# A change to a kernel

A Trainium2 kernel in Tile. Each change is traced through the code before it is run; then its result is given, and at the end why.

## The inputs

From the reference program:

~~~python
D_MODEL = 1024
BATCH = 1
SEQ = 256
DEPTH = 1
MOBA_HEADS = 8
MOBA_HEAD_DIM = 64
MOBA_WIDTH = MOBA_HEADS * MOBA_HEAD_DIM
MOBA_BLOCK = 256
MOBA_TOPK = 3
MOBA_Q_CHUNK = 16
ROPE_THETA = 10000.0
GLA_HEADS = 4
GLA_DK = D_MODEL // 4
GLA_DV = D_MODEL // 2
GLA_HEAD_K = GLA_DK // GLA_HEADS
GLA_HEAD_V = GLA_DV // GLA_HEADS
GLA_GATE_RANK = 16
GLA_GATE_NORM = 16.0
GLA_CHUNK = 64
N_BRANCH = 2
RMS_EPS = 1e-6
NEG_INF = -1e30
IN_SPLITS = (
    MOBA_WIDTH, MOBA_WIDTH, MOBA_WIDTH, MOBA_WIDTH,
    GLA_DK, GLA_DK, GLA_DV, GLA_DV,
    GLA_GATE_RANK,
    D_MODEL, D_MODEL,
)
N_IN = sum(IN_SPLITS)
kernel_name = "hybrid_moba_gla_gated_merge"
_drawn_inputs = setup_inputs
def setup_inputs(seed: int = 0) -> dict:
    key = jax.random.key(seed)
    ks = jax.random.split(key, 11)
    nrm = jax.random.normal
    return {
        "x": nrm(ks[0], (BATCH, SEQ, D_MODEL), jnp.float32),
        "norm_in_g": 1.0 + 0.01 * nrm(ks[1], (DEPTH, D_MODEL), jnp.float32),
        "w_in": nrm(ks[2], (DEPTH, D_MODEL, N_IN), jnp.float32) * D_MODEL ** -0.5,
        "b_merge": 0.01 * nrm(ks[3], (DEPTH, N_BRANCH, D_MODEL), jnp.float32),
        "w_gla_fg2": nrm(ks[4], (DEPTH, GLA_GATE_RANK, GLA_DK), jnp.float32) * GLA_GATE_RANK ** -0.5,
        "b_gla_fg": 0.1 * nrm(ks[5], (DEPTH, GLA_DK), jnp.float32),
        "gla_norm_g": 1.0 + 0.01 * nrm(ks[6], (DEPTH, GLA_HEAD_V), jnp.float32),
        "w_proj_a": nrm(ks[7], (DEPTH, MOBA_WIDTH, D_MODEL), jnp.float32) * MOBA_WIDTH ** -0.5,
        "w_proj_b": nrm(ks[8], (DEPTH, GLA_DV, D_MODEL), jnp.float32) * GLA_DV ** -0.5,
        "w_out": nrm(ks[9], (DEPTH, D_MODEL, D_MODEL), jnp.float32) * D_MODEL ** -0.5,
        "norm_f_g": 1.0 + 0.01 * nrm(ks[10], (D_MODEL,), jnp.float32),
    }
def setup_inputs(seed=0):
    import zlib
    import numpy as np
    out = dict(_drawn_inputs(seed))
    spreads = {}
    factors = {'norm_in_g': 8.0,
     'b_merge': 43.487,
     'b_gla_fg': 4.095,
     'gla_norm_g': 60.027,
     'norm_f_g': 34.052}
    for name, (base, spread) in spreads.items():
        noise = np.random.default_rng([zlib.crc32(name.encode()), seed]).standard_normal(out[name].shape)
        drawn = base * np.exp(spread * noise) if base else spread * noise
        out[name] = __import__('jax').numpy.asarray(drawn.astype(out[name].dtype))
    for name, factor in factors.items():
        out[name] = (out[name] * factor).astype(out[name].dtype)
    return out
~~~

## The kernel

This version passes the check below. Lines that stand in the diff are not repeated here, as marked.

~~~python
from contextlib import ExitStack
import numpy as np
import concourse.bass as bass
import concourse.tile as tile
from concourse import mybir
from concourse.masks import make_identity
# ... lines 7 to 12 stand in the diff
AX = mybir.AxisListType
PSUM = bass.MemoryType.PSUM
P = 128
S = 256
NT = S // P
D = 1024
KD = D // P
H = 8
DH = 64
HP = H // 2
GH = 4
GDV = 128
CH = 64
NC = S // CH
LEVELS = (32, 16, 8, 4, 2, 1)
NL = len(LEVELS)
EPS = 1e-6
NEG = -1e30
C_MQ, C_MK, C_MV, C_MG = 0, 512, 1024, 1536
C_GQ, C_GV, C_GG, C_FG, C_GA, C_GB = 2048, 2560, 3072, 3584, 3600, 4624
RANK = 16
def constants():
    half = DH // 2
    inv = (1.0 / (10000.0 ** (np.arange(half, dtype=np.float32) / np.float32(half)))).astype(np.float32)
    ang = np.arange(S, dtype=np.float32)[:, None] * inv[None, :]
    cos, sin = np.cos(ang).astype(np.float32), np.sin(ang).astype(np.float32)
    rope = np.concatenate([cos, cos, -sin, sin], axis=1)
    i = np.arange(P)
    causal = np.zeros((P, 2 * P), np.float32)
    causal[:, P:] = np.where(i[None, :] <= i[:, None], 0.0, NEG)
    t = np.arange(CH)
    w = np.zeros((CH, NL + 2, CH), np.float32)
    masks = np.zeros((CH, NL + 1, CH), np.int32)
    for n, step in enumerate(LEVELS):
        ref = (t // (2 * step)) * 2 * step + step - 1
        upper = t % (2 * step) >= step
        q = (t[:, None] > ref[None, :]) & (t[:, None] <= t[None, :])
        k = (t[:, None] > t[None, :]) & (t[:, None] <= ref[None, :])
        w[:, n] = np.where(upper[None, :], q, k)
        same = (t[:, None] // (2 * step)) == (t[None, :] // (2 * step))
        masks[:, n] = same & ~upper[:, None] & upper[None, :]
    w[:, NL] = t[:, None] <= t[None, :]
    w[:, NL + 1] = t[:, None] > t[None, :]
    masks[:, NL] = np.eye(CH)
    w = w.reshape(CH, -1)
    masks = masks.reshape(CH, -1)
    return {
        "rope": rope,
        "causal": causal,
        "sums": np.concatenate([w, w]),
        "masks": np.concatenate([masks, masks]),
    }
@with_exitstack
def layer(ctx, tc, x, norm_in_g, w_in, b_merge, w_fg2, b_fg, gla_g, w_pa, w_pb, w_out, norm_f_g,
# ... lines 67 to 212 stand in the diff
    KS = one.tile([P, 2, NC, CH], F32, name="KS")
    QP = one.tile([P, 2, NC, CH], F32, name="QP")
    K128 = one.tile([P, 2, P], F32, name="K128")
    Q128 = one.tile([P, 2, P], F32, name="Q128")
# ... lines 217 to 231 stand in the diff
        a = work.tile([P, NT, 256], F32, name="fa", tag="t512", bufs=4)
        g = work.tile([P, NT, 256], F32, name="fgg", tag="t512", bufs=4)
        nc.vector.tensor_scalar(g, fg, 0.0, None, op0=OP.min)
        nc.vector.scalar_tensor_tensor(a, g, 2.0, fg, op0=OP.mult, op1=OP.subtract)
        nc.scalar.activation(a, a, AF.Exp)
# ... lines 237 to 278 stand in the diff
            for l in ls:
                for g, (t, ct) in enumerate(order):
# ... lines 281 to 292 stand in the diff
                yield 1
        ready.add("levels")
# ... lines 295 to 316 stand in the diff
                    mm(oo, AT2[:, h % 2, h // 2, :], vals["GV"][:, 0, h * P:(h + 1) * P], start=True, stop=False)
                mm(oo, ATf[:, h % 2, t * 2 + h // 2, :], vals["GV"][:, t, h * P:(h + 1) * P], start=(t == 0), stop=True)
            sq = work.tile([P, 512], F32, name="sq", tag="t512", bufs=4)
            s4 = work.tile([P, 4], F32, name="s4")
            ob = work.tile([P, 512], F32, name="ob")
            nc.scalar.activation(sq, o, AF.Square)
            nc.vector.tensor_reduce(s4, sq.rearrange("p (h e) -> p h e", h=GH), axis=AX.X, op=OP.add)
            nc.vector.tensor_scalar(s4, s4, 1.0 / GDV, EPS, op0=OP.mult, op1=OP.add)
            nc.gpsimd.tensor_tensor(s4, s4, mhalf, op=OP.pow)
            for h in range(GH):
# ... lines 327 to 434 stand in the diff
            for t in range(NT):
                b = work.tile([P, 512], F32, name="rotb", tag="t512", bufs=4)
# ... lines 437 to 572 stand in the diff
            out_mm(t, n, 1)
            ns = slice(n * 512, (n + 1) * 512)
            nc.vector.tensor_add(y[:, t, ns], po[t, n], xt[:, t, ns])
            nc.scalar.activation(junk[:, ns], y[:, t, ns], AF.Square, accum_out=fss[:, t, n:n + 1])
        nc.vector.tensor_add(frs[:, t:t + 1], fss[:, t, 0:1], fss[:, t, 1:2])
        nc.vector.tensor_scalar(frs[:, t:t + 1], frs[:, t:t + 1], 1.0 / D, EPS, op0=OP.mult, op1=OP.add)
        nc.gpsimd.tensor_tensor(frs[:, t:t + 1], frs[:, t:t + 1], mhalf[:, :1], op=OP.pow)
        for n in range(2):
            ns = slice(n * 512, (n + 1) * 512)
            nc.vector.scalar_tensor_tensor(y[:, t, ns], y[:, t, ns], frs[:, t:t + 1], nfb[:, ns],
                                           op0=OP.mult, op1=OP.mult)
            nc.sync.dma_start(out[t * P:(t + 1) * P, ns], y[:, t, ns])
_INS = ["x", "norm_in_g", "w_in", "b_merge", "w_gla_fg2", "b_gla_fg", "gla_norm_g", "w_proj_a", "w_proj_b",
        "w_out", "norm_f_g"]
_ROWS = ("b_gla_fg", "gla_norm_g", "norm_f_g")
def kernel(**inputs):
    import concourse.bacc as _bacc
    from concourse.bass_utils import run_bass_kernel_spmd as _run
    nc = _bacc.Bacc("TRN2", target_bir_lowering=False, num_devices=1)
    arrays, args = {}, []
    def given(name, a):
        arrays[f"in_{name}_dram"] = a
        args.append(nc.dram_tensor(f"in_{name}_dram", a.shape, mybir.dt.from_np(a.dtype), kind="ExternalInput").ap())
    for name in _INS:
        a = np.ascontiguousarray(inputs[name])
        if name == "norm_f_g":
            a = a[None]
        elif name not in _ROWS:
            a = a[0]
        given(name, np.ascontiguousarray(a))
    for name, a in constants().items():
        given(name, np.ascontiguousarray(a))
    args.append(nc.dram_tensor("out_0_dram", (S, D), F32, kind="ExternalOutput").ap())
    with tile.TileContext(nc) as tc:
        layer(tc, *args)
    r = _run(nc, [arrays], core_ids=[0])
    return r.results[0]["out_0_dram"].reshape(1, S, D)
~~~

## The check

Each version is built for the chip and then run in the instruction-level simulator with its race detector on. The run must end, and the outputs must be finite and agree with the reference within bounds. A version can fail by a data race, a semaphore race, a deadlock, NaN or inf, wrong values, a read of memory that it has not written, or a refusal by the build. The simulator fills memory that was never written with NaN and refuses most reads of bytes that still belong to an earlier tile. Tile gives a tile its slot at its first write; tiles of one tag take their slots in the order in which the code first writes them, while other ready work may be reordered; a deadlock over slots is found when the kernel is built. The race detector takes semaphore waits and drains, with what follows from them, as order. Queue order serves between TensorE's matmuls and transposes, except in the row-tile case below; on another engine it does not order a compute instruction's write after an earlier compute instruction's read, whatever the distance. It also counts as data races, when nothing orders them, two engines on one PSUM bank and 32-partition quadrant, reads included; two matmuls from different row tiles of one tiling mode into one bank and quadrant; and two Pool instructions in which different Q7 cores both read or both write the same 16 partitions, the cores being counted from each operand's start partition. A wait on an engine's compute instruction covers its earlier compute instructions. Most reads of SBUF or PSUM bytes last written under another tensor's name are refused, padding included.

## Change 1, to the kernel above

~~~diff
--- before.py
+++ after.py
@@ -7,6 +7,7 @@
 from concourse._compat import with_exitstack
 F32 = mybir.dt.float32
 F32R = mybir.dt.float32r
+BF16 = mybir.dt.bfloat16
 I32 = mybir.dt.int32
 AF = mybir.ActivationFunctionType
 OP = mybir.AluOpType
@@ -67,146 +68,176 @@
           rope, causal, sums, masks, out):
     nc = tc.nc
     one = ctx.enter_context(tc.tile_pool(name="one", bufs=1))
-    ring = ctx.enter_context(tc.tile_pool(name="ring", bufs=3))
+    ring = ctx.enter_context(tc.tile_pool(name="ring", bufs=4))
     work = ctx.enter_context(tc.tile_pool(name="work", bufs=2))
     psum = ctx.enter_context(tc.tile_pool(name="psum", bufs=4, space=PSUM))
     ctx.enter_context(tc.manual_schedule())
-    mm = nc.tensor.matmul
+    clock = [0.0]
+    def mm(out, lhsT, rhs, start, stop):
+        nc.tensor.matmul(out, lhsT, rhs, start=start, stop=stop)
+        n = out.free_size() / 2400
+        clock[0] += n if rhs.dtype == F32R else 4 * n
+    def transpose(out, in_, identity):
+        nc.tensor.transpose(out, in_, identity)
+        clock[0] += 0.11
     def f32(ap):
         return ap.bitcast(F32)
-    def acc(name):
-        return psum.tile([P, 512], F32, name=name, tag="acc")
+    def flat(ap):
+        return ap.rearrange("p a b -> p (a b)")
+    def bank(name, tag="acc", bufs=4):
+        return psum.tile([P, 512], F32, name=name, tag=tag, bufs=bufs)
     def small(name):
-        return psum.tile([P, 512], F32, name=name, tag="small")
+        return bank(name, "small", 3)
+    chunks = []
+    groups = []
+    def group(kind, name, src, c0, n, nk, step=2):
+        ids = []
+        if kind == "F":
+            parts = [(c0 + p, 256, k0, 4) for p in range(0, n, 256) for k0 in range(0, nk, 4)]
+        else:
+            parts = [(c0, n, k0, step) for k0 in range(0, nk, step)]
+        for c, w, k0, k in parts:
+            ids.append(len(chunks))
+            chunks.append(dict(src=src, c0=c, n=w, k0=k0, nk=k))
+        groups.append(dict(kind=kind, name=name, ids=ids, nk=nk))
+    group("K", "mg", w_in, C_MG, 512, KD, 1)
+    group("G", "gg", w_in, C_GG, 528, KD)
+    group("F", "gqk", w_in, C_GQ, 512, KD)
+    group("T", "mq", w_in, C_MQ, 512, KD)
+    group("T", "mk", w_in, C_MK, 512, KD)
+    group("T", "mv", w_in, C_MV, 512, KD)
+    group("T", "gv", w_in, C_GV, 512, KD)
+    for n, c in (("ga", C_GA), ("gb", C_GB)):
+        for h in range(2):
+            group("F", f"{n}{h}", w_in, c + h * 512, 512, KD)
+    for h in range(2):
+        group("F", f"pa{h}", w_pa, h * 512, 512, 4)
+        group("F", f"pb{h}", w_pb, h * 512, 512, 4)
+    for h in range(2):
+        group("O", f"o{h}", w_out, h * 512, 512, KD)
+    WMAX = 1056
+    loaded = [0]
+    done = [0]
+    def load_to(n):
+        while loaded[0] < min(len(chunks), n):
+            c = chunks[loaded[0]]
+            size = c["nk"] * c["n"]
+            raw = ring.tile([P, WMAX], F32, name="raw", bufs=6)
+            c["raw"] = raw[:, :size]
+            nc.sync.dma_start(
+                c["raw"].rearrange("p (k n) -> p k n", n=c["n"]),
+                c["src"][c["k0"] * P:(c["k0"] + c["nk"]) * P, c["c0"]:c["c0"] + c["n"]].rearrange(
+                    "(k p) n -> p k n", p=P),
+            )
+            loaded[0] += 1
+    def split_to(n):
+        while done[0] < min(len(chunks), n):
+            c = chunks[done[0]]
+            size = c["nk"] * c["n"]
+            hi = ring.tile([P, WMAX], F32R, name="hi", bufs=4)
+            lo = ring.tile([P, WMAX], F32R, name="lo", bufs=4)
+            nc.scalar.copy(hi[:, :size], c["raw"])
+            nc.vector.tensor_sub(lo[:, :size], c["raw"], f32(hi[:, :size]))
+            c["hi"] = hi[:, :size].rearrange("p (k n) -> p k n", n=c["n"])
+            c["lo"] = lo[:, :size].rearrange("p (k n) -> p k n", n=c["n"])
+            done[0] += 1
+    def prefetch(i):
+        load_to(i + 5)
+        split_to(i + 3)
     xt = one.tile([P, NT, D], F32, name="xt")
-    for t in range(NT):
-        nc.sync.dma_start(xt[:, t, :], x[t * P:(t + 1) * P, :])
+    xr = x.rearrange("(t p) d -> p t d", p=P)
     vrow = one.tile([32, P], F32, name="vrow")
     nc.scalar.dma_start(vrow[0:8, :], norm_in_g.rearrange("(k p) -> k p", p=P))
+    nc.sync.dma_start(xt[:, :, :512], xr[:, :, :512])
     nc.scalar.dma_start(vrow[8:24, :], b_merge.rearrange("n (k p) -> (n k) p", p=P))
-    ident = one.tile([P, P], F32, name="ident")
-    make_identity(nc, ident)
-    mhalf = one.tile([P, 4], F32, name="mhalf")
-    nc.gpsimd.memset(mhalf, -0.5)
-    chunks = []
-    def chunk(src, c0, n, k0, nk, loads=None):
-        chunks.append(dict(src=src, c0=c0, n=n, k0=k0, nk=nk))
-        return len(chunks) - 1
-    groups = []
-    def group(kind, name, src, c0, n, nk, pieces, by="k"):
-        ids = []
-        if by == "k":
-            step = nk // pieces
-            for p in range(pieces):
-                ids.append(chunk(src, c0, n, p * step, step))
-        else:
-            for p in range(n // 256):
-                for k0 in range(0, nk, 4):
-                    ids.append(chunk(src, c0 + p * 256, 256, k0, 4))
-        groups.append(dict(kind=kind, name=name, ids=ids, nk=nk, n=n))
-    group("T", "gg", w_in, C_GG, 528, KD, 4)
-    group("F", "mg", w_in, C_MG, 512, KD, 4, "n")
-    group("T", "mq", w_in, C_MQ, 512, KD, 4)
-    group("T", "mk", w_in, C_MK, 512, KD, 4)
-    group("F", "gqk", w_in, C_GQ, 512, KD, 4, "n")
-    group("T", "mv", w_in, C_MV, 512, KD, 4)
-    group("T", "gv", w_in, C_GV, 512, KD, 4)
-    for n, c in (("ga", C_GA), ("gb", C_GB)):
-        for h in range(2):
-            group("F", f"{n}{h}", w_in, c + h * 512, 512, KD, 4, "n")
-    for h in range(2):
-        group("F", f"pa{h}", w_pa, h * 512, 512, 4, 2, "n")
-        group("F", f"pb{h}", w_pb, h * 512, 512, 4, 2, "n")
-    for h in range(2):
-        group("O", f"o{h}", w_out, h * 512, 512, KD, 4)
-    WMAX = 1056
-    def load(i):
-        c = chunks[i]
-        size = c["nk"] * c["n"]
-        raw = ring.tile([P, WMAX], F32, name="raw", bufs=6)
-        c["raw"] = raw[:, :size]
-        nc.sync.dma_start(
-            raw[:, :size].rearrange("p (k n) -> p k n", n=c["n"]),
-            c["src"][c["k0"] * P:(c["k0"] + c["nk"]) * P, c["c0"]:c["c0"] + c["n"]].rearrange(
-                "(k p) n -> p k n", p=P),
-        )
-    def split(i):
-        c = chunks[i]
-        size = c["nk"] * c["n"]
-        hi = ring.tile([P, WMAX], F32R, name="hi", bufs=4)
-        lo = ring.tile([P, WMAX], F32R, name="lo", bufs=4)
-        nc.scalar.copy(hi[:, :size], c["raw"])
-        nc.vector.tensor_sub(lo[:, :size], c["raw"], f32(hi[:, :size]))
-        c["hi"] = hi[:, :size].rearrange("p (k n) -> p k n", n=c["n"])
-        c["lo"] = lo[:, :size].rearrange("p (k n) -> p k n", n=c["n"])
-    loaded = [0]
-    done = [0]
-    def prefetch(i, ahead_load, ahead_split):
-        while loaded[0] < min(len(chunks), i + 1 + ahead_load):
-            load(loaded[0])
-            loaded[0] += 1
-        while done[0] < min(len(chunks), i + 1 + ahead_split):
-            split(done[0])
-            done[0] += 1
-    for i in range(4):
-        load(i)
-    loaded[0] = 4
+    load_to(2)
+    nc.sync.dma_start(xt[:, :, 512:], xr[:, :, 512:])
+    load_to(6)
     ropet = one.tile([P, NT, 4, 32], F32, name="ropet")
     causalt = one.tile([P, 2 * P], F32, name="causalt")
-    sumsf = one.tile([P, 512], F32, name="sumsf")
+    sumsf = work.tile([P, 512], F32, name="sumsf", tag="t512", bufs=4)
     masksb = one.tile([P, NL + 1, CH], I32, name="masksb")
     fgw = one.tile([32, 256], F32, name="fgw")
     ggb = one.tile([P, GDV], F32, name="ggb")
     nfb = one.tile([P, D], F32, name="nfb")
-    nc.scalar.dma_start(fgw[0:RANK, :], w_fg2)
-    nc.scalar.dma_start(fgw[RANK:RANK + 1, :], b_fg)
-    nc.scalar.dma_start(sumsf, sums)
-    nc.scalar.dma_start(ggb, gla_g.to_broadcast([P, GDV]))
-    nc.scalar.dma_start(ropet.rearrange("p t a b -> p t (a b)"), rope.rearrange("(t p) c -> p t c", p=P))
-    nc.scalar.dma_start(causalt, causal)
-    nc.scalar.dma_start(masksb.rearrange("p a b -> p (a b)"), masks)
-    nc.scalar.dma_start(nfb, norm_f_g.to_broadcast([P, D]))
-    ss = one.tile([P, NT], F32, name="ss")
-    rs = one.tile([P, NT], F32, name="rs")
-    xs = one.tile([P, NT, D], F32, name="xs", tag="m0")
+    small_loads = [
+        (ropet.rearrange("p t a b -> p t (a b)"), rope.rearrange("(t p) c -> p t c", p=P)),
+        (ggb, gla_g.to_broadcast([P, GDV])),
+        (fgw[0:RANK, :], w_fg2),
+        (fgw[RANK:RANK + 1, :], b_fg),
+        (sumsf, sums),
+        (flat(masksb), masks),
+        (causalt, causal),
+        (nfb, norm_f_g.to_broadcast([P, D])),
+    ]
+    zero = one.tile([P, 512], BF16, name="zero")
+    nc.vector.memset(zero, 0.0)
+    ones = one.tile([P, P], F32, name="ones")
+    nc.vector.memset(ones, 1.0)
+    mhalf = one.tile([P, 4], F32, name="mhalf")
+    nc.vector.memset(mhalf, -0.5)
+    start = one.tile([P, 1], F32, name="start")
+    nc.scalar.activation(start, mhalf[:, :1], AF.Sigmoid)
+    ident = one.tile([P, P], F32, name="ident")
+    make_identity(nc, ident)
+    idle = small("idle")
+    for _ in range(8):
+        nc.tensor.matmul(idle, zero[:, :P], zero, start=True, stop=True)
     xh = one.tile([P, KD, S], F32R, name="xh", tag="xh")
     xl = one.tile([P, KD, S], F32R, name="xl", tag="xl")
     vecs = one.tile([P, 24], F32, name="vecs")
-    vp = acc("vp")
-    nc.tensor.transpose(vp[:, :24], vrow[:24, :], ident[:24, :24])
+    vp = bank("vp")
+    transpose(vp[:, :24], vrow[:24, :], ident[:24, :24])
     nc.vector.tensor_copy(vecs, vp[:, :24])
-    xp = [small(f"xp{k}") for k in range(4)]
-    for t in range(NT):
-        nc.scalar.activation(xs[:, t, :], xt[:, t, :], AF.Square, accum_out=ss[:, t:t + 1])
-        nc.vector.tensor_scalar(rs[:, t:t + 1], ss[:, t:t + 1], 1.0 / D, EPS, op0=OP.mult, op1=OP.add)
-        nc.gpsimd.tensor_tensor(rs[:, t:t + 1], rs[:, t:t + 1], mhalf[:, :1], op=OP.pow)
-        nc.vector.tensor_scalar(xs[:, t, :], xt[:, t, :], rs[:, t:t + 1], None, op0=OP.mult)
-        for k in range(KD):
-            nc.tensor.transpose(xp[k // 2][:, (k % 2) * S + t * P:(k % 2) * S + t * P + P],
-                                xs[:, t, k * P:(k + 1) * P], ident)
-    for k in range(KD):
-        src = xp[k // 2][:, (k % 2) * S:(k % 2) * S + S]
-        nc.scalar.activation(xh[:, k, :], src, AF.Copy, scale=vecs[:, k:k + 1])
-        nc.vector.scalar_tensor_tensor(xl[:, k, :], src, vecs[:, k:k + 1], f32(xh[:, k, :]),
-                                       op0=OP.mult, op1=OP.subtract)
-        if k == 1:
-            prefetch(0, 3, 0)
-        if k == 3:
-            prefetch(1, 3, 0)
+    def x_part(half):
+        for q in range(2 * half, 2 * half + 2):
+            xp = bank(f"xp{q}").rearrange("p (k s) -> p k s", s=S)
+            for kk in range(2):
+                for t in range(NT):
+                    k = 2 * q + kk
+                    transpose(xp[:, kk, t * P:(t + 1) * P], xt[:, t, k * P:(k + 1) * P], ident)
+            for kk in range(2):
+                k = 2 * q + kk
+                nc.scalar.activation(xh[:, k, :], xp[:, kk, :], AF.Copy, scale=vecs[:, k:k + 1])
+                nc.vector.scalar_tensor_tensor(xl[:, k, :], xp[:, kk, :], vecs[:, k:k + 1], f32(xh[:, k, :]),
+                                               op0=OP.mult, op1=OP.subtract)
+            if half == 0:
+                split_to(q + 1)
+    ss = one.tile([P, NT, 2], F32, name="ss")
+    rs = one.tile([P, NT], F32, name="rs")
+    rB = one.tile([P, S], F32, name="rB")
+    junk = one.tile([P, D], F32, name="junk", tag="m0")
+    def squares(half):
+        cs = slice(half * 512, half * 512 + 512)
+        for t in range(NT):
+            nc.scalar.activation(junk[:, :512], xt[:, t, cs], AF.Square, accum_out=ss[:, t, half:half + 1])
+    def rms():
+        nc.vector.tensor_add(rs, ss[:, :, 0], ss[:, :, 1])
+        nc.vector.tensor_scalar(rs, rs, 1.0 / D, EPS, op0=OP.mult, op1=OP.add)
+        nc.gpsimd.tensor_tensor(rs, rs, mhalf[:, :NT], op=OP.pow)
+    def rms_rows():
+        r = bank("r")
+        for t in range(NT):
+            diag = work.tile([P, P], F32, name="diag")
+            nc.vector.tensor_scalar(diag, ident, rs[:, t:t + 1], None, op0=OP.mult)
+            mm(r[:, t * P:(t + 1) * P], ones, diag, start=True, stop=True)
+        nc.scalar.copy(rB, r[:, :S])
+    x_part(0)
     vals = {}
+    sg = {}
+    merged = []
     mgz = one.tile([P, HP, S], F32, name="mgz")
     ggz = one.tile([P, NT, 512], F32, name="ggz")
     gqT = one.tile([P, 2, S], F32, name="gqT")
     gkT = one.tile([P, 2, S], F32, name="gkT")
-    sg = {}
     oah = one.tile([P, HP, S], F32R, name="oah")
     oal = one.tile([P, HP, S], F32R, name="oal")
     obh = one.tile([P, GH, S], F32R, name="obh")
     obl = one.tile([P, GH, S], F32R, name="obl")
     qT = one.tile([P, HP, S], F32, name="qT")
     kT = one.tile([P, HP, S], F32, name="kT")
+    gfs = one.tile([P, NT, RANK], F32, name="gfs")
     gfT = one.tile([32, S], F32, name="gfT")
-    nc.gpsimd.memset(gfT, 1.0)
     sumsr = one.tile([P, 512], F32R, name="sumsr")
     gs = one.tile([P, 2, NT, 256], F32R, name="gs")
     EX = [one.tile([P, NC, 512], F32, name=f"EX{ct}", tag=f"EX{ct}") for ct in range(2)]
@@ -217,15 +248,22 @@
     AT = one.tile([P, 2, NT, 2, CH], F32, name="AT")
     ATf = one.tile([P, 2, NT * 2, P], F32, name="ATf")
     AT2 = one.tile([P, 2, 2, P], F32, name="AT2")
+    nc.gpsimd.memset(gfT, 1.0)
     nc.gpsimd.memset(AT, 0.0)
     nc.gpsimd.memset(ATf, 0.0)
     ready = set()
     def until(*names):
         while not all(n in ready for n in names):
-            yield 1
+            yield 0
+    halves64 = [slice(0, 64), slice(64, 128)]
     def gla():
         yield from until("gg")
-        nc.vector.tensor_copy(sumsr, sumsf)
+        yield 1.5
+        tr = small("gft")
+        for t in range(NT):
+            transpose(tr[:RANK, t * P:(t + 1) * P], gfs[:, t, :], ident)
+        nc.scalar.copy(gfT[:RANK, :], tr[:RANK, :S])
+        yield 1.5
         fg = small("fg").rearrange("p (t c) -> p t c", t=NT)
         for t in range(NT):
             mm(fg[:, t, :], gfT[:RANK + 1, t * P:(t + 1) * P], fgw[:RANK + 1, :], start=True, stop=True)
@@ -237,42 +275,43 @@
         nc.scalar.activation(a, a, AF.Ln, bias=1.0)
         nc.vector.tensor_sub(g, g, a)
         for r in range(2):
-            o = 1 - r
-            rr, oo = slice(r * 64, r * 64 + 64), slice(o * 64, o * 64 + 64)
+            rr, oo = halves64[r], halves64[1 - r]
             nc.vector.tensor_copy(gs[rr, r], g[rr])
             nc.vector.tensor_sub(gs[oo, r], g[rr], f32(gs[rr, r]))
-        yield 4
+        yield 11
         for ct in range(2):
             for c in range(NC):
                 e = small("e")
                 mm(e, gs[:, c % 2, c // 2, ct * P:(ct + 1) * P], sumsr, start=True, stop=True)
                 nc.scalar.activation(EX[ct][:, c, :], e, AF.Exp, scale=1.0 / 16)
-                yield 1
+                yield 0.9
         yield from until("gqk")
+        yield 2
         ex = [e.rearrange("p c (l t) -> p c l t", l=NL + 2) for e in EX]
         q4 = gqT.rearrange("p a (c t) -> p a c t", t=CH)
         k4 = gkT.rearrange("p a (c t) -> p a c t", t=CH)
         def halves(ap, n, which):
             return ap.rearrange("p g (b h j) -> p g b h j", h=2, j=n)[:, :, :, which, :]
-        for l, n in enumerate(LEVELS):
+        def factors(l):
+            n = LEVELS[l]
             for ct in range(2):
                 for which, src in ((0, k4), (1, q4)):
                     e = halves(ex[ct][:, :, l, :], n, which)
                     nc.vector.tensor_mul(e, e, halves(src[:, ct], n, which))
+        order = [(t, ct) for t in range(NT) for ct in range(2)]
+        ATr = AT.rearrange("p r t a s -> p r (t a) s")
+        for l in range(NL):
+            factors(l)
             yield 1
+        last = NL * CH + CH - 1
         for ct in range(2):
             nc.vector.tensor_mul(KS[:, ct], ex[ct][:, :, NL + 1, :], k4[:, ct])
             nc.vector.tensor_mul(QP[:, ct], ex[ct][:, :, NL, :], q4[:, ct])
-        yield 1
-        for ct in range(2):
-            last = NL * CH + CH - 1
             nc.vector.tensor_scalar(K128[:, ct, :CH], KS[:, ct, 0, :], EX[ct][:, 1, last:last + 1], None, op0=OP.mult)
             nc.vector.tensor_scalar(Q128[:, ct, CH:], QP[:, ct, 3, :], EX[ct][:, 2, last:last + 1], None, op0=OP.mult)
         nc.gpsimd.tensor_copy(K128[:, :, CH:], KS[:, :, 1, :])
         nc.gpsimd.tensor_copy(Q128[:, :, :CH], QP[:, :, 2, :])
-        order = [(t, ct) for t in range(NT) for ct in range(2)]
-        half = [slice(0, 64), slice(64, 128)]
-        ATr = AT.rearrange("p r t a s -> p r (t a) s")
+        yield 1
         for l0 in range(0, NL + 1, 2):
             ls = range(l0, min(l0 + 2, NL + 1))
             a = [small(f"a{r}").rearrange("p (l g t) -> p l g t", l=2, t=CH) for r in range(2)]
@@ -281,12 +320,12 @@
                     for par in range(2):
                         c = 2 * t + par
                         for r in range(2):
-                            rows = half[r]
+                            rows = halves64[r]
                             if l < NL:
                                 lhs = rhs = ex[ct][rows, c, l, :]
                             else:
                                 lhs, rhs = gkT[rows, ct, c * CH:(c + 1) * CH], gqT[rows, ct, c * CH:(c + 1) * CH]
-                            mm(a[r][half[par], l - l0, g, :], lhs, rhs, start=True, stop=True)
+                            mm(a[r][halves64[par], l - l0, g, :], lhs, rhs, start=True, stop=True)
                 for r in range(2):
                     nc.vector.copy_predicated(ATr[:, r], masksb[:, l:l + 1, :].to_broadcast([P, 4, CH]),
                                               a[r][:, l - l0])
@@ -295,22 +334,23 @@
         a = [small(f"b{r}")[:64, :256].rearrange("p (g t) -> p g t", t=CH) for r in range(2)]
         for g, (t, ct) in enumerate(order):
             for r in range(2):
-                mm(a[r][:, g, :], KS[half[r], ct, 2 * t, :], QP[half[r], ct, 2 * t + 1, :], start=True, stop=True)
+                mm(a[r][:, g, :], KS[halves64[r], ct, 2 * t, :], QP[halves64[r], ct, 2 * t + 1, :],
+                   start=True, stop=True)
         for r in range(2):
             nc.scalar.copy(ATf[:64, r, :, CH:], a[r])
             nc.scalar.copy(ATf[:64, r, :, :CH], ATr[:64, r])
             nc.scalar.copy(ATf[64:, r, :, CH:], ATr[64:, r])
-        yield 1
+        yield 2
         a = [small(f"c{r}")[:, :256].rearrange("p (g t) -> p g t", t=P) for r in range(2)]
         for ct in range(2):
             for r in range(2):
-                mm(a[r][:, ct, :], K128[half[r], ct, :], Q128[half[r], ct, :], start=True, stop=True)
+                mm(a[r][:, ct, :], K128[halves64[r], ct, :], Q128[halves64[r], ct, :], start=True, stop=True)
         for r in range(2):
             nc.scalar.copy(AT2[:, r], a[r])
         yield from until("gv")
-        yield 2
+        yield 3
         for t in range(NT):
-            o = small("o")
+            o = bank("o", "side", 1)
             for h in range(GH):
                 oo = o[:, h * P:(h + 1) * P]
                 if t:
@@ -327,108 +367,107 @@
                 hs = slice(h * P, (h + 1) * P)
                 nc.vector.scalar_tensor_tensor(ob[:, hs], o[:, hs], s4[:, h:h + 1], ggz[:, t, hs],
                                                op0=OP.mult, op1=OP.mult)
-            yield 3
+            yield 7
             tr = small("tr")
             for h in range(GH):
-                nc.tensor.transpose(tr[:, h * P:(h + 1) * P], ob[:, h * P:(h + 1) * P], ident)
+                transpose(tr[:, h * P:(h + 1) * P], ob[:, h * P:(h + 1) * P], ident)
             tr = tr.rearrange("p (h t) -> p h t", t=P)
             nc.scalar.copy(obh[:, :, t * P:(t + 1) * P], tr)
             nc.vector.tensor_sub(obl[:, :, t * P:(t + 1) * P], tr, f32(obh[:, :, t * P:(t + 1) * P]))
             yield 1
         ready.add("ob")
+    rotated = {}
+    pvs = {}
+    def rotary(name, dst):
+        yield from until(name)
+        yield 6
+        for pair in range(2):
+            tr = small("qk")
+            for i in range(2):
+                hp = 2 * pair + i
+                for t in range(NT):
+                    transpose(tr[:, i * S + t * P:i * S + (t + 1) * P], rotated[name][:, t, hp * P:(hp + 1) * P], ident)
+            nc.scalar.copy(flat(dst[:, 2 * pair:2 * pair + 2, :]), tr)
+            yield 1
+        ready.add(name + "T")
+    def head(h):
+        rows, hp = halves64[h % 2], h // 2
+        sc = small("sc")
+        mm(sc[:, :P], qT[rows, hp, :P], kT[rows, hp, :P], start=True, stop=True)
+        mm(sc[:, P:P + S], qT[rows, hp, P:], kT[rows, hp, :], start=True, stop=True)
+        sm = work.tile([P, 384], F32, name="sm", bufs=4)
+        mx = work.tile([P, 2], F32, name="mx", bufs=4)
+        den = work.tile([P, 2], F32, name="den", bufs=4)
+        parts = ((slice(0, P), causalt[:, P:]), (slice(P, 3 * P), causalt))
+        for t, (cs, mask) in enumerate(parts):
+            nc.vector.tensor_tensor_reduce(sm[:, cs], sc[:, cs], mask, 1.0, -3e38, op0=OP.add,
+                                           op1=OP.max, accum_out=mx[:, t:t + 1])
+        nc.vector.tensor_scalar(mx, mx, -0.125, None, op0=OP.mult)
+        for t, (cs, mask) in enumerate(parts):
+            nc.scalar.activation(sm[:, cs], sm[:, cs], AF.Exp, bias=mx[:, t:t + 1], scale=0.125,
+                                 accum_out=den[:, t:t + 1])
+        nc.vector.reciprocal(den, den)
+        for t, (cs, mask) in enumerate(parts):
+            nc.vector.tensor_scalar(sm[:, cs], sm[:, cs], den[:, t:t + 1], None, op0=OP.mult)
+        yield 6
+        pt = small("pt")
+        for j in range(3):
+            transpose(pt[:, j * P:(j + 1) * P], sm[:, j * P:(j + 1) * P], ident)
+        pts = work.tile([P, 384], F32, name="pts", bufs=3)
+        nc.scalar.copy(pts, pt[:, :384])
+        yield 2.5
+        pair = h // 4
+        if h % 4 == 0:
+            pvs[pair] = bank("pv", "side", 1)
+        pv = pvs[pair][rows, (h % 4 // 2) * S:(h % 4 // 2) * S + S]
+        vs = slice(h * DH, (h + 1) * DH)
+        mm(pv, vals["V"][:, 0, vs], pts[:, :S], start=True, stop=False)
+        mm(pv[:, P:], vals["V"][:, 1, vs], pts[:, S:], start=False, stop=True)
+        if h % 4 == 3:
+            hs = slice(2 * pair, 2 * pair + 2)
+            oa = work.tile([P, 512], F32, name="oa", tag="t512", bufs=4)
+            nc.vector.tensor_mul(oa, pvs[pair], flat(mgz[:, hs, :]))
+            nc.scalar.copy(flat(oah[:, hs, :]), oa)
+            nc.vector.tensor_sub(flat(oal[:, hs, :]), oa, f32(flat(oah[:, hs, :])))
+            ready.add(f"oa{pair}")
     def attention():
-        rot = {}
-        for name, dst in (("mq", qT), ("mk", kT)):
-            yield from until(name)
-            for pair in range(2):
-                tr = small("qk")
-                for i in range(2):
-                    hp = 2 * pair + i
-                    for t in range(NT):
-                        nc.tensor.transpose(tr[:, i * S + t * P:i * S + (t + 1) * P],
-                                            rotated[name][:, t, hp * P:(hp + 1) * P], ident)
-                nc.scalar.copy(dst[:, 2 * pair:2 * pair + 2, :].rearrange("p a b -> p (a b)"), tr)
-                yield 1
-            ready.add("qT" if name == "mq" else "kT")
-        yield from until("mv")
-        for pair in range(2):
-            pv = None
-            probs = {}
-            for stage in range(6):
-                if stage < 4:
-                    h = 4 * pair + stage
-                    rows, hp = slice((h % 2) * 64, (h % 2) * 64 + 64), h // 2
-                    sc = small("sc")
-                    mm(sc[:, :P], qT[rows, hp, :P], kT[rows, hp, :P], start=True, stop=True)
-                    mm(sc[:, P:P + S], qT[rows, hp, P:], kT[rows, hp, :], start=True, stop=True)
-                    sm = work.tile([P, 384], F32, name="sm", bufs=3)
-                    mx = work.tile([P, 2], F32, name="mx", bufs=3)
-                    den = work.tile([P, 2], F32, name="den", bufs=3)
-                    parts = ((slice(0, P), causalt[:, P:]), (slice(P, 3 * P), causalt))
-                    for t, (cs, mask) in enumerate(parts):
-                        nc.vector.tensor_tensor_reduce(sm[:, cs], sc[:, cs], mask, 1.0, -3e38, op0=OP.add,
-                                                       op1=OP.max, accum_out=mx[:, t:t + 1])
-                    nc.vector.tensor_scalar(mx, mx, -0.125, None, op0=OP.mult)
-                    for t, (cs, mask) in enumerate(parts):
-                        nc.scalar.activation(sm[:, cs], sm[:, cs], AF.Exp, bias=mx[:, t:t + 1], scale=0.125,
-                                             accum_out=den[:, t:t + 1])
-                    nc.vector.reciprocal(den, den)
-                    for t, (cs, mask) in enumerate(parts):
-                        nc.vector.tensor_scalar(sm[:, cs], sm[:, cs], den[:, t:t + 1], None, op0=OP.mult)
-                    probs[stage] = sm
-                    yield 1
-                if stage >= 2:
-                    s = stage - 2
-                    h = 4 * pair + s
-                    pt = small("pt")
-                    for j in range(3):
-                        nc.tensor.transpose(pt[:, j * P:(j + 1) * P], probs[s][:, j * P:(j + 1) * P], ident)
-                    pts = work.tile([P, 384], F32, name="pts", bufs=3)
-                    nc.scalar.copy(pts, pt[:, :384])
-                    yield 1
-                    if s == 0:
-                        pv = small("pv")
-                    pvs = pv[(h % 2) * 64:(h % 2) * 64 + 64, (s // 2) * S:(s // 2) * S + S]
-                    vs = slice(h * DH, (h + 1) * DH)
-                    mm(pvs, vals["V"][:, 0, vs], pts[:, :S], start=True, stop=False)
-                    mm(pvs[:, P:], vals["V"][:, 1, vs], pts[:, S:], start=False, stop=True)
-            oa = work.tile([P, 512], F32, name="oa", tag="t512", bufs=4)
-            hs = slice(2 * pair, 2 * pair + 2)
-            nc.vector.tensor_mul(oa, pv, mgz[:, hs, :].rearrange("p a b -> p (a b)"))
-            nc.scalar.copy(oah[:, hs, :].rearrange("p a b -> p (a b)"), oa)
-            nc.vector.tensor_sub(oal[:, hs, :].rearrange("p a b -> p (a b)"), oa,
-                                 f32(oah[:, hs, :].rearrange("p a b -> p (a b)")))
-            yield 1
+        yield from until("mqT", "mkT", "mv")
+        yield 1
+        for h in range(H):
+            start_side(head(h))
+            yield 2.6
+        yield from until("oa0", "oa1")
         ready.add("oa")
-    rotated = {}
-    class Side:
-        def __init__(self, gen):
-            self.gen, self.wait, self.over = gen, 0, False
-        def tick(self):
-            if self.over:
-                return
-            if self.wait > 1:
-                self.wait -= 1
-                return
-            try:
-                self.wait = next(self.gen)
-            except StopIteration:
-                self.over = True
-    sides = [Side(gla()), Side(attention())]
+    sides = []
+    def start_side(gen):
+        sides.append([gen, 0.0])
     def tick():
-        for s in sides:
-            s.tick()
-    def after(g, ps):
-        name = g["name"]
+        for s in list(sides):
+            if s[1] <= clock[0]:
+                try:
+                    s[1] = next(s[0]) + clock[0]
+                except StopIteration:
+                    sides.remove(s)
+    def wait_for(*names):
+        while not all(n in ready for n in names):
+            clock[0] += 0.5
+            tick()
+    start_side(gla())
+    start_side(rotary("mq", qT))
+    start_side(rotary("mk", kT))
+    start_side(attention())
+    def after_rows(name, ps):
         if name == "gg":
-            nc.scalar.copy(gfT[:RANK, :], ps[2][:RANK, :S])
             for t in range(NT):
-                sgm = work.tile([P, 512], F32, name="sgm", tag="t512", bufs=4)
-                nc.scalar.activation(sgm, ps[t], AF.Sigmoid)
-                nc.vector.tensor_mul(ggz[:, t, :], ps[t], sgm)
-                nc.gpsimd.tensor_mul(ggz[:, t, :].rearrange("p (h e) -> p h e", h=GH),
-                                     ggz[:, t, :].rearrange("p (h e) -> p h e", h=GH),
-                                     ggb[:, None, :].to_broadcast([P, GH, GDV]))
+                nc.vector.tensor_scalar(gfs[:, t, :], ps[t, 1][:, 248:264], rs[:, t:t + 1], None, op0=OP.mult)
+            for t in range(NT):
+                for b, n in ((0, 264), (1, 248)):
+                    sgm = work.tile([P, 512], F32, name="sgm", tag="t512", bufs=4)
+                    nc.scalar.activation(sgm[:, :n], ps[t, b][:, :n], AF.Sigmoid, scale=rs[:, t:t + 1])
+                    nc.vector.scalar_tensor_tensor(ggz[:, t, b * 264:b * 264 + n], ps[t, b][:, :n], rs[:, t:t + 1],
+                                                   sgm[:, :n], op0=OP.mult, op1=OP.mult)
+                z = ggz[:, t, :].rearrange("p (h e) -> p h e", h=GH)
+                nc.gpsimd.tensor_mul(z, z, ggb[:, None, :].to_broadcast([P, GH, GDV]))
         elif name in ("mq", "mk"):
             r = one.tile([P, NT, 512], F32, name="rot" + name, tag="V" if name == "mq" else "GV")
             rotated[name] = r
@@ -437,136 +476,155 @@
                 p4 = ps[t].rearrange("p (h a d) -> p h a d", a=2, d=32)
                 b4 = b.rearrange("p (h a d) -> p h a d", a=2, d=32)
                 r3 = r[:, t, :].rearrange("p (h d) -> p h d", d=64)
-                cos = ropet[:, t, 0:2, :].rearrange("p a d -> p (a d)")
+                cos = flat(ropet[:, t, 0:2, :])
                 nc.vector.tensor_mul(r3, ps[t].rearrange("p (h d) -> p h d", d=64),
                                      cos[:, None, :].to_broadcast([P, H, 64]))
                 for a in range(2):
                     nc.vector.tensor_mul(b4[:, :, a, :], p4[:, :, 1 - a, :],
                                          ropet[:, t, 2 + a:3 + a, :].to_broadcast([P, H, 32]))
                 nc.gpsimd.tensor_add(r[:, t, :], r[:, t, :], b)
-        elif name == "mv":
-            while not {"qT", "kT"} <= ready:
-                tick()
-            vals["V"] = one.tile([P, NT, 512], F32, name="V", tag="V")
+        elif name in ("mv", "gv"):
+            if name == "mv":
+                wait_for("mqT", "mkT")
+            v = one.tile([P, NT, 512], F32, name=name, tag="V" if name == "mv" else "GV")
+            vals["V" if name == "mv" else "GV"] = v
             for t in range(NT):
-                nc.scalar.copy(vals["V"][:, t, :], ps[t])
-        elif name == "gv":
-            vals["GV"] = one.tile([P, NT, 512], F32, name="GV", tag="GV")
-            for t in range(NT):
-                nc.scalar.copy(vals["GV"][:, t, :], ps[t])
+                nc.scalar.activation(v[:, t, :], ps[t], AF.Copy, scale=rs[:, t:t + 1])
         ready.add(name)
-    def after_bank(g, b, ps):
-        name = g["name"]
-        if name == "mg":
-            sgm = work.tile([P, 512], F32, name="sgm", tag="t512", bufs=4)
-            nc.scalar.activation(sgm, ps, AF.Sigmoid)
-            nc.vector.tensor_mul(mgz[:, 2 * b:2 * b + 2, :].rearrange("p a b -> p (a b)"), ps, sgm)
-        elif name == "gqk":
-            if b == 0:
-                nc.scalar.activation(gqT.rearrange("p a b -> p (a b)"), ps, AF.Copy, scale=0.125)
-            else:
-                nc.vector.tensor_copy(gkT.rearrange("p a b -> p (a b)"), ps)
+    rB2 = rB[:, None, :].to_broadcast([P, 2, S])
+    def after_bank(name, b, ps):
+        p2 = ps.rearrange("p (a s) -> p a s", s=S)
+        if name == "gqk":
+            nc.vector.scalar_tensor_tensor((gqT, gkT)[b], p2, (0.125, 1.0)[b], rB2, op0=OP.mult, op1=OP.mult)
         elif name[:2] in ("ga", "gb"):
             br = name[:2] == "gb"
+            d = int(name[2]) * 4 + b * 2
+            s = sg[name[:2]]
+            nc.vector.tensor_mul(s[:, d:d + 2, :], p2, rB2)
             for i in range(2):
-                d = int(name[2]) * 4 + b * 2 + i
-                nc.scalar.activation(sg[name[:2]][:, d, :], ps[:, i * S:(i + 1) * S], AF.Sigmoid,
-                                     bias=vecs[:, 8 + 8 * br + d:9 + 8 * br + d])
+                v = 8 + 8 * br + d + i
+                nc.scalar.activation(s[:, d + i, :], s[:, d + i, :], AF.Sigmoid, bias=vecs[:, v:v + 1])
         elif name[:2] == "pa":
             d = int(name[2]) * 4 + b * 2
-            s = sg["ga"][:, d:d + 2, :].rearrange("p a b -> p (a b)")
+            s = flat(sg["ga"][:, d:d + 2, :])
             nc.vector.tensor_mul(s, ps, s)
         elif name[:2] == "pb":
             d = int(name[2]) * 4 + b * 2
-            sl = slice(d, d + 2)
-            fl = lambda ap: ap[:, sl, :].rearrange("p a b -> p (a b)")
+            def cut(ap):
+                return flat(ap[:, d:d + 2, :])
             m = work.tile([P, 512], F32, name="m", tag="t512", bufs=4)
-            nc.vector.tensor_mul(m, ps, fl(sg["gb"]))
-            nc.vector.tensor_add(m, m, fl(sg["ga"]))
-            nc.scalar.copy(fl(merged[0]), m)
-            nc.vector.tensor_sub(fl(merged[1]), m, f32(fl(merged[0])))
-    merged = []
+            nc.vector.tensor_mul(m, ps, cut(sg["gb"]))
+            nc.vector.tensor_add(m, m, cut(sg["ga"]))
+            nc.scalar.copy(cut(merged[0]), m)
+            nc.vector.tensor_sub(cut(merged[1]), m, f32(cut(merged[0])))
+    def three(o, ah, al, bh, bl, first, last):
+        mm(o, ah, bh, start=first, stop=False)
+        mm(o, ah, bl, start=False, stop=False)
+        mm(o, al, bh, start=False, stop=last)
     for g in groups:
-        ids = g["ids"]
-        name = g["name"]
-        if g["kind"] == "T":
-            ps = [acc(f"{name}{t}") for t in range(NT)]
-            if name == "gg":
-                ps.append(acc("fgp"))
+        ids, name = g["ids"], g["name"]
+        if g["kind"] == "K":
+            ps = [small(f"{name}{f}") for f in range(3)] + [bank(f"{name}3", "side", 1)]
             for i in ids:
-                prefetch(i, 4, 2)
+                c = chunks[i]
+                k = c["k0"]
+                if k == 2:
+                    x_part(1)
+                    squares(0)
+                load_to(i + 5)
+                split_to(i + 3)
+                nc.sync.dma_start(*small_loads[k])
+                if k == 4:
+                    squares(1)
+                    rms()
+                    rms_rows()
+                for f in range(4):
+                    fs = slice(f * P, (f + 1) * P)
+                    three(ps[f][:, :S], c["hi"][:, 0, fs], c["lo"][:, 0, fs], xh[:, k, :], xl[:, k, :],
+                          k == 0, k == KD - 1)
+            for f in range(4):
+                nc.vector.tensor_mul(mgz[:, f, :], ps[f][:, :S], rB)
+            sgm = one.tile([P, HP, S], F32, name="mgs", tag="m0")
+            nc.scalar.activation(sgm, mgz, AF.Sigmoid)
+            nc.gpsimd.tensor_mul(mgz, mgz, sgm)
+            nc.vector.tensor_copy(sumsr, sumsf)
+            for t in range(NT):
+                r = flat(ropet[:, t])
+                nc.vector.tensor_scalar(r, r, rs[:, t:t + 1], None, op0=OP.mult)
+        elif g["kind"] == "G":
+            ps = {(t, b): bank(f"{name}{t}{b}") for t in range(NT) for b in range(2)}
+            for i in ids:
+                prefetch(i)
                 c = chunks[i]
                 for kk in range(c["nk"]):
                     k = c["k0"] + kk
-                    first, last = k == 0, k == KD - 1
                     for t in range(NT):
                         ts = slice(t * P, (t + 1) * P)
-                        mm(ps[t], xh[:, k, ts], c["hi"][:, kk, :512], start=first, stop=False)
-                        mm(ps[t], xh[:, k, ts], c["lo"][:, kk, :512], start=False, stop=False)
-                        mm(ps[t], xl[:, k, ts], c["hi"][:, kk, :512], start=False, stop=last)
-                    if name == "gg":
-                        o = ps[2][:RANK, :S]
-                        mm(o, c["hi"][:, kk, 512:528], xh[:, k, :], start=first, stop=False)
-                        mm(o, c["hi"][:, kk, 512:528], xl[:, k, :], start=False, stop=False)
-                        mm(o, c["lo"][:, kk, 512:528], xh[:, k, :], start=False, stop=last)
+                        for b in range(2):
+                            bs = slice(b * 264, (b + 1) * 264)
+                            three(ps[t, b][:, :264], xh[:, k, ts], xl[:, k, ts], c["hi"][:, kk, bs],
+                                  c["lo"][:, kk, bs], k == 0, k == KD - 1)
                     tick()
-            after(g, ps)
+            after_rows(name, ps)
+        elif g["kind"] == "T":
+            ps = [bank(f"{name}{t}") for t in range(NT)]
+            for i in ids:
+                prefetch(i)
+                c = chunks[i]
+                for kk in range(c["nk"]):
+                    k = c["k0"] + kk
+                    for t in range(NT):
+                        ts = slice(t * P, (t + 1) * P)
+                        three(ps[t], xh[:, k, ts], xl[:, k, ts], c["hi"][:, kk, :], c["lo"][:, kk, :],
+                              k == 0, k == KD - 1)
+                        tick()
+            after_rows(name, ps)
         elif g["kind"] == "F":
             src = {"pa": (oah, oal), "pb": (obh, obl)}.get(name[:2], (xh, xl))
-            if name[:2] == "pa":
-                while "oa" not in ready:
-                    tick()
-            if name[:2] == "pb":
-                while "ob" not in ready:
-                    tick()
             if name == "ga0":
                 sg["ga"] = one.tile([P, KD, S], F32, name="sa", tag="m0")
             if name == "gb0":
-                while "levels" not in ready:
-                    tick()
+                wait_for("levels")
                 sg["gb"] = one.tile([P, KD, S], F32, name="sb", tag="EX0")
+            if name == "pa0":
+                wait_for("oa")
             if name == "pb0":
-                mh = one.tile([P, KD, S], F32R, name="mh", tag="xh")
-                ml = one.tile([P, KD, S], F32R, name="ml", tag="xl")
-                merged.extend([mh, ml])
+                wait_for("ob")
+                merged.extend(one.tile([P, KD, S], F32R, name=n, tag=t) for n, t in (("mh", "xh"), ("ml", "xl")))
             nk = g["nk"]
             per = nk // 4
             for b in range(len(ids) // per):
                 i = ids[b * per]
-                prefetch(i + per - 1, 4, 2)
-                ps = acc(name)
+                prefetch(i + per - 1)
+                ps = bank(name)
                 for j in range(2):
                     o = ps[:, j * S:(j + 1) * S]
                     fs = slice(j * P, (j + 1) * P)
                     for k in range(nk):
                         c = chunks[i + k // 4]
-                        mm(o, c["hi"][:, k % 4, fs], src[0][:, k, :], start=(k == 0), stop=False)
-                        mm(o, c["hi"][:, k % 4, fs], src[1][:, k, :], start=False, stop=False)
-                        mm(o, c["lo"][:, k % 4, fs], src[0][:, k, :], start=False, stop=(k == nk - 1))
-                        if k % 4 == 3:
+                        three(o, c["hi"][:, k % 4, fs], c["lo"][:, k % 4, fs], src[0][:, k, :], src[1][:, k, :],
+                              k == 0, k == nk - 1)
+                        if k % 2 == 1:
                             tick()
-                after_bank(g, b, ps)
+                after_bank(name, b, ps)
             ready.add(name)
-        else:
-            pass
     oids = [i for g in groups if g["kind"] == "O" for i in g["ids"]]
     po = {}
     y = one.tile([P, NT, D], F32, name="y", tag="m0")
-    junk = one.tile([P, D], F32, name="junk", tag="EX1")
+    junk = one.tile([P, D], F32, name="junk2", tag="EX1")
     fss = one.tile([P, NT, 2], F32, name="fss")
     frs = one.tile([P, NT], F32, name="frs")
     def out_mm(t, n, half):
         for k in range(4 * half, 4 * half + 4):
             c = chunks[oids[4 * n + k // 2]]
-            kk = k % 2
             ts = slice(t * P, (t + 1) * P)
-            mm(po[t, n], merged[0][:, k, ts], c["hi"][:, kk, :], start=(k == 0), stop=False)
-            mm(po[t, n], merged[0][:, k, ts], c["lo"][:, kk, :], start=False, stop=False)
-            mm(po[t, n], merged[1][:, k, ts], c["hi"][:, kk, :], start=False, stop=(k == KD - 1))
-    prefetch(oids[-1], 0, 0)
+            three(po[t, n], merged[0][:, k, ts], merged[1][:, k, ts], c["hi"][:, k % 2, :], c["lo"][:, k % 2, :],
+                  k == 0, k == KD - 1)
+    load_to(len(chunks))
+    split_to(len(chunks))
     for n in range(2):
         for t in range(NT):
-            po[t, n] = small(f"po{t}{n}")
+            po[t, n] = bank(f"po{t}{n}")
             out_mm(t, n, 0)
     for t in range(NT):
         for n in range(2):
~~~

### Trace

1. Hunks in order.
 - Imports: adds `BF16`.
 - Setup: `mm`/`transpose` advance `clock`; PSUM becomes `acc` 4, `small` 3, `side` 1; new loader and groups; `sumsf` moves to tag `t512`; new `zero`, `ones`, `idle`, `x_part`, `rms_rows`, `gfs`.
 - `gla`: new yields; `o` moves to `side`.
 - Attention: becomes `rotary`, `head`, `attention`, with `pv` on `side`.
 - Main loop: kinds K, G, T, F; RMS scale is applied after the matmuls; `po` moves to `acc`.

2. PSUM space: 4 + 3 + 1 = 8 banks of 2 KiB, exactly what the Trainium skill's PSUM page gives. The K group takes three `small` and the `side` bank; `idle` is finished by then, and `xp*` and `r` use `acc`. It fits.

3. First writes. `small_loads[k]` runs for k = 0..7 and has eight entries. `sumsf` (entry 4) lands before `nc.vector.tensor_copy(sumsr, sumsf)`, `ropet` (entry 0) before its scaling by `rs`. `x_part(0)` fills k 0..3 and `x_part(1)` at k = 2 fills 4..7. `gfT` row 16 keeps the 1.0 of its memset. Every byte has a writer.

4. Arithmetic. `rms_rows`: ones.T @ diag gives `rs[n]` on every row. G splits 528 as 264 + 264; bank 1 holds 248 gate columns, then 16 at `248:264`, which go to `gfs`. `gqT` gets 0.125·rB. All agree with the old formula.

5. Rings. At chunk i, `split_to(i + 3)` writes chunk i+2 into a slot of i−2, already consumed. In the O phase, eight chunks share four `hi` slots: o0–o3 fill them, 4 and 5 take those of 0 and 1, then 6 and 7 take those of 4 and 5 after the first halves. PE's order permits this.

6. Two plus one fit.

7. `side`, one slot. `pvs[pair] = bank("pv", "side", 1)` is first written in head 0's third segment and last read by `nc.vector.tensor_mul(oa, pvs[pair], ...)` in head 3's; it stays open across yields. `o = bank("o", "side", 1)` in `gla` wants the same slot. Can `o` be emitted while `pv` is open? The clock is deterministic, so it can be run.

8. Costs: each of gqk, mq, mk, mv, gv has 16 ticks of six or three matmuls worth 0.64. Sides: `e` 0.213, a level 16·64·4/2400 = 1.707, `sc` 0.64, `pt` 0.33, pv 0.64, rotary pair 0.88. `gla` is first in `sides`. From gg ready at 0:
 - gqk: transposes at 2.56, `fg` at 4.70, wake 16.55; group ends 11.31.
 - mq: `e0` at 17.07, `e3` at 21.55; ends 22.41.
 - mk: `e7` at 27.53, factors 0–2 at 31.18, 33.34, 34.62; rotary mq at 29.66 and 31.82; ends 35.26.
 - mv: factors 3–5, KS at 39.74, level 0 at 41.02, levels 1–4 at 44.25, 47.47, 50.46, 53.45; rotary mk finishes; ends 55.79, with `gla` waking at 56.15 and levels 5, 6 left.

9. gv, clock restarted at 0 (`gla` wakes at 0.36):
 - 0.64: level 5, to 2.35; attention yields 1.
 - 3.63: level 6, to 5.33; head 0 is started, `sc` at 5.97, wake 12.61.
 - 7.25: the b products; head 1 started. 10.66: the c products; head 2 started.
 - 13.43: head 0 `pt`, wake 16.26. 14.40: head 3 started; its `sc` at 15.04, wake 21.68.
 - 16.32: head 0 writes `pv`. The `side` slot is now held.
 - 19.85, tick 16: head 1 pv; clock 20.82, then gv becomes ready.
 - ga0, 21.46: `yield from until("gv")` ends, `yield 3`, wake 24.46.
 - 22.10: head 3 `pt`, wake 24.93. 23.71: head 2 pv, clock 24.35.
 - 24.99: both `gla` and head 3 are due, and `gla` comes first in `for s in list(sides)`.
 So `o` is written in the code after heads 0–2's pv and before head 3's.

10. Could reordering of ready work save it, PE letting head 3's pv matmuls pass the blocked `o`? The release of `pv` also needs the read into `oa = work.tile(..., tag="t512")`. In `gla`'s segment `sq`, also `t512`, is first written from `o`, and precedes `oa` in the code. First writes of one tag keep code order, so `oa` waits for `sq`, `sq` for `o`, `o` for the `side` slot, that slot for the release of `pv`, and that for the read into `oa`. The cycle closes even with reordering; in plain program order PE alone blocks at `o`.

11. Is the margin too thin, 24.46 against 24.93? The second `o` is a check: t = 1 comes after 25.84 + 7 + 0.44 + 1, about 35–36. Pair 1's `pv` opens near 29 (head 4's `sc` at 18.57, wake 25.21, then 2.5) and closes near 39 (head 7 begins about 28.5). That `o` lies well inside the window, with several units to spare, and makes the same cycle with `sq` and `oa`. A small error in the hand clock removes neither.

12. Remaining places: `pa0` waits for `oa`, `pb0` for `ob`. `po` in `acc` finds its four banks released by `after_bank`. Tag `m0` passes `junk`, `mgs`, `sa`, `y` in order. ScalarE and VectorE reads of one bank are of one tensor, which Tile orders.

13. Weighing: the arithmetic, rings and other banks close. The single `side` slot, shared by a `pv` open across four heads and by `gla`'s `o`, gives a slot cycle fixed by the trace-time clock. The forecast is a deadlock, found at the build.

Verdict before the run: it deadlocks (chance of passing: 12 in 100).

### Result

The version deadlocked.

~~~text
DeadlockException: Deadlock detected!
Tile o_1372 (needed by I-1373, InstMatmult from kernel.py::77) is waiting for a slot of tag 'side' of pool 'psum' (bufs=1); all of that tag's slots are held by pv_1269.
Tile raw_1648 (needed by I-1649, InstDMACopy from kernel.py::127) is waiting for a slot of tag 'raw' (without tag= or offset=, a tile's tag is its name) of pool 'ring' (bufs=6); all of that tag's slots are held by raw_1313, raw_1315, raw_1464, raw_1466, raw_1577, raw_1579.
If the tiles on a line above must be live at the same time, raise bufs= for their tag or give some of them another tag.
  line 664, in kernel: with tile.TileContext(nc) as tc:
~~~

## Trying a fix

Steps 7, 9 and 10 found this: `o_1372`, wanted by matmul I-1373, meets the one `side` slot held by `pv_1269`. `raw_1648` is the jam behind it. `gla` can wait until no `pv` is open; a second `side` slot would exceed step 2's eight banks.

~~~diff
--- before.py
+++ after.py
@@ -351,4 +351,6 @@
         yield 3
         for t in range(NT):
+            while pvs:
+                yield 0
             o = bank("o", "side", 1)
             for h in range(GH):
@@ -427,5 +429,5 @@
             hs = slice(2 * pair, 2 * pair + 2)
             oa = work.tile([P, 512], F32, name="oa", tag="t512", bufs=4)
-            nc.vector.tensor_mul(oa, pvs[pair], flat(mgz[:, hs, :]))
+            nc.vector.tensor_mul(oa, pvs.pop(pair), flat(mgz[:, hs, :]))
             nc.scalar.copy(flat(oah[:, hs, :]), oa)
             nc.vector.tensor_sub(flat(oal[:, hs, :]), oa, f32(flat(oah[:, hs, :])))
~~~

`pvs` is non-empty exactly while a `pv` is open, and `o` is written and read out without a yield, so the two no longer overlap in code order. `sq` then precedes `oa` only outside an open `pv`. At worst `o` waits for head 7, and `wait_for("ob")` keeps ticking until it ends. PSUM stays at eight banks. A race or wrong value hidden until now is the remaining risk. Chance of passing: 80 in 100.

The patched version passed the check.

The run confirms that the cycle over `side` is gone and that no other fault shows in the check; the patched version was not run on a chip. It does not show which of the two `o` tiles or which pair was caught. The patch cures the fault and keeps the three PSUM tags. It gives up emitting `o` while a `pv` is open, so `obh` may be filled later. The two hunks were tested only together.

## Why change 1 failed

The deciding rule comes from the check's text: Tile gives a tile its slot at its first write, and tiles of one tag are first written in the order of the code. The slot returns only after the last use of its holder, so a tile held open across a `yield` must not share a single slot with a tile that another generator may write in between, where the holder's last use has to wait behind that write, as through `sq` and `oa` here.

Before the change, `pv` and `o` both came from `small`, with four slots. An open `pv` left three there, and `o` was read out within its own segment.

On a chip. The build stops while the instructions are being ordered, so no program exists and nothing reaches a chip.

The trace in hindsight. The forecast was right. Steps 7, 9 and 10 decided it, and the message settled step 11's doubt about the clock margin, though not which pair or which `o` was caught. The single clock values of steps 8 and 9 were not run. Step 12's "`po` in `acc` finds its four banks released by `after_bank`" was not traced bank by bank, and the patched version keeps those lines and passes. Step 8 has one false cost: a rotary pair is four transposes (two `i` by two `t`) at 0.11, so 0.44 and not 0.88. Its times after 29.66 are therefore off, mk ending at 34.38 and mv at 54.03, but `gla` still wakes 0.36 after mv ends with levels 5 and 6 left, so step 9 stands. Step 10's `t512` argument rests on the stated first-write order and on no guess.

To carry over. When side generators share a PSUM tag with one slot, check whether a tile stays open across a `yield` while another generator can write a tile of that tag before the first one's last read.
